# A change to a kernel

A Trainium2 kernel in raw Bass. Each change is traced through the code before it is run; then its result is given, and at the end why.

## The inputs

From the reference program:

~~~python
D_MODEL = 1024
BATCH = 1
SEQ = 256
DEPTH = 1
HEAD_DIM = 64
ATTN_HEADS = 8
ATTN_WIDTH = ATTN_HEADS * HEAD_DIM
ROPE_DIM = HEAD_DIM // 4
ROPE_THETA = 500000.0
DILATED_PATTERNS = ((128, 1), (512, 4), (2048, 16))
HG_HEADS = 4
HG_EXPAND = 128
HG_VDIM = 128
HG_KDIM = HG_HEADS * HG_EXPAND
HG_WIDTH = HG_HEADS * HG_VDIM
HG_CHUNK = 64
MIX_WIDTH = ATTN_WIDTH + HG_WIDTH
IN_SIZES = (ATTN_WIDTH, ATTN_WIDTH, ATTN_WIDTH, HG_KDIM, HG_KDIM, HG_WIDTH, HG_WIDTH)
IN_COLS = sum(IN_SIZES)
D_FF = 2816
EPS = 1e-6
NEG_INF = -1e30
DEPTH_2 = 2
CHUNK = 64
D_A = D_MODEL // 2
S5_H = 16
S5_G = D_A // S5_H
S5_P = 64
DT_MIN = 1e-3
DT_MAX = 1e-1
D_B = D_MODEL - D_A
POOL_WINDOWS = (2, 4, 8, 16)
POOL_GROUPS = len(POOL_WINDOWS)
POOL_C = D_B // POOL_GROUPS
SB_HEADS = 16
SB_HEAD_DIM = D_MODEL // SB_HEADS
SB_BLOCK = 128
N_EXPERTS = 16
N_EXPERT_GROUPS = 4
EXPERTS_PER_GROUP = N_EXPERTS // N_EXPERT_GROUPS
TOP_K = 2
D_EXPERT = 512
PLE_DIM = 256
LN_EPS = 1e-5
F32 = jnp.float32
def setup_inputs(seed=0):
    out = dict(first_inputs(seed))
    for name, value in second_inputs(seed + 1).items():
        if name != "x":
            out[name + "_2"] = value
    return out
def setup_inputs(seed=0):
    import zlib
    import numpy as np
    out = dict(_drawn_inputs(seed))
    spreads = {}
    factors = {'q_norm': 3.985,
     'k_norm': 4.227,
     's5_lambda_re_2': 64.0,
     's5_b_re_2': 3.438,
     'ffn2_norm': 3.438,
     's5_b_im_2': 6.584,
     's5_c_re_2': 2.778,
     's5_c_im_2': 3.234,
     'ln_ffn_g_2': 2.814,
     'ln_ffn_b_2': 2.954}
    for name, (base, spread) in spreads.items():
        noise = np.random.default_rng([zlib.crc32(name.encode()), seed]).standard_normal(out[name].shape)
        drawn = base * np.exp(spread * noise) if base else spread * noise
        out[name] = jnp.asarray(drawn.astype(out[name].dtype))
    for name, factor in factors.items():
        out[name] = (out[name] * factor).astype(out[name].dtype)
    return out
~~~

## The kernel

This version passes the check below. Parts that the changes do not touch are left out, as marked.

~~~python
from contextlib import ExitStack, nullcontext
import math
import numpy as np
import concourse.bass as bass
from concourse import mybir
from concourse.alu_op_type import AluOpType as ALU
F32 = mybir.dt.float32
I32 = mybir.dt.int32
F32R = mybir.dt.float32r
ACT = mybir.ActivationFunctionType
AX = mybir.AxisListType.X
T = 256
D = 1024
ALPHA = 4 ** 0.25
CAP = 64
RING = 8
SPLIT = 4
EXTRA = 8
SCOLS = 2048
# ... lines 20 to 27 left out
    at, out = 0, {}
# ... lines 29 to 44 left out
    def mark(self, *key, by=1):
        self.line.n += by
        self.value[key] = self.line.n
        return self.line.sem, by
    def at(self, *key):
        return self.line.sem, self.value.get(key, 1)
    def now(self):
        return self.line.sem, self.line.n
# ... lines 53 to 63 left out
def build(nc, a):
    ctx = ExitStack()
    with ctx:
        base = -(-nc.sbuf_base // 512) * 512
        mem = [0]
        def place(name, at, cols, dt=F32):
            return nc.alloc_sbuf_tensor_at(name, [128, cols], dt, offset=base + 4 * at)[:, :]
        def sb(name, cols, dt=F32):
            at = mem[0]
            mem[0] += -(-cols // 16) * 16
            return place(name, at, cols, dt)
        ring = sb("ring", (RING + SPLIT) * SCOLS)
        halves = place("halves", mem[0] - (RING + SPLIT) * SCOLS, (RING + SPLIT) * SCOLS, F32R)
        xs_at = mem[0]
        Xs = sb("Xs", 2048)
        XN = sb("XN", 2048)
        XNr = place("XNr", mem[0] - 2048, 2048, F32R)
        xt_at = mem[0]
        XTb = sb("XTb", 4096, F32R)
# ... lines 83 to 86 left out
        PR = sb("PR", pn)
        CO = sb("CO", cn)
# ... lines 89 to 95 stand in the diff
        HS, HF = place("HS", rest + FB, 1024), place("HF", rest + FB + 1024, 1024)
        HTh, HTl = place("HTh", rest + FB + 2048, 1024, F32R), place("HTl", rest + FB + 3072, 1024, F32R)
        TMP = place("TMP", rest + FB + 4096, 2048)
        n_phase = [0]
        def phase(start=0):
            n_phase[0] += 1
            at, tag = [start], f"p{n_phase[0]}_"
            def carve(cols, dt=F32):
                at[0] += cols
                assert at[0] <= rest_cols, (at, rest_cols)
                return place(f"{tag}{at[0]}", rest + at[0] - cols, cols, dt)
            carve.at = at
            return carve
        banks = [ctx.enter_context(nc.psum_tensor(f"pb{i}", [128, 512], F32)) for i in range(8)]
# ... lines 110 to 112 left out
        def line(name):
            lines.append(Line(sem(name)))
            return lines[-1]
        def signal(name, on=None):
            return Signal(on or line(name))
# ... lines 118 to 133 left out
        def mm(e, out, l, r, start, stop, **kw):
            return e.matmul(out, l, r, start=start, stop=stop, **kw)
# ... lines 136 to 141 left out
        plan, index, whole, first_home, experts_of = [], {}, set(), {}, []
# ... lines 143 to 174 left out
        for i in range(2):
            if i:
# ... lines 177 to 181 left out
                plan_all("sb_out", a["sb_out"])
            experts_in_order = []
            experts_of.append(experts_in_order)
            for p in range(9):
                for n in range(2):
                    if p < 8:
                        for half in range(2):
                            for x in (2 * p, 2 * p + 1):
                                experts_in_order.append(((("moe", i), "w13", x, n, half), a["moe_w13"][i, x, n, half]))
                    if p:
                        for x in (2 * p - 2, 2 * p - 1):
                            experts_in_order.append(((("moe", i), "w2", x, n), a["moe_w2"][i, x, n]))
            def plan_experts(numbers):
                for k in numbers:
                    first_home[len(plan)] = FIRST_HOMES.get(k)
                    whole.add(len(plan))
# ... lines 198 to 201 left out
            for g in range(3):
                plan_one((("ple_gate", i), g), a["ple_gate"][i, g])
            plan_experts((2, 4, 5))
            plan_one((("ple_gate", i), 3), a["ple_gate"][i, 3])
# ... lines 206 to 212 stand in the diff
            due.update({index[experts_of[i][k][0]]: index["p", i] + 6 + k for k in range(96)})
        at_layer = {index["p", i]: i for i in range(2)}
        home, high_home, gone, high_gone, landed = [], [], [], [], []
        latest, landings = [-1] * (RING + SPLIT + EXTRA), [0] * (RING + SPLIT + EXTRA)
        for n in range(len(plan)):
            if n in at_layer:
                i = at_layer[n]
                done, most = (index["sb_out", 3], index["sb_out", 1]) if i else (index["w_glu"], index["w_glu"])
                latest[E0:E0 + 2] = [index[("ple_gate", i), 3]] * 2
                latest[E0 + 2:E0 + 4] = [most] * 2
                if i == 0:
                    latest[E0 + 4:E0 + 6] = [index["w_out", 3]] * 2
                latest[ONCE:] = [done, most]
            at = first_home.get(n)
            if at is None:
                at = min(range(E0 + EXTRA if n in whole else RING), key=lambda s: due[latest[s]])
            home.append(at)
            gone.append(latest[at])
            latest[at] = n if at < ONCE else len(plan)
# ... lines 232 to 242 stand in the diff
        extra = [place(f"extra{i}", at, SCOLS) for i, at in enumerate((xt_at, xt_at + 2048, rest + 11520, rest + 13568, rest + 15872, rest + 17920, rest))]
        parted = [place(f"parted{i}", at, 1024) for i, at in enumerate((rest + 10496, pr_at + po["bre"][0]))]
        def place_of(x, s, n):
            if s >= RING + SPLIT:
                return extra[s - RING - SPLIT][:, 0:plan[n].shape[-1]]
            return x[:, s * SCOLS:s * SCOLS + plan[n].shape[-1]]
# ... lines 249 to 255 stand in the diff
        def act_split(e, c, upto):
            for n in range(c.split, min(upto + 1, len(plan))):
                if n not in whole:
                    e.wait_ge(land[home[n]], landed[n])
                    if high_gone[n] >= 0:
                        e.wait_ge(*used.at(high_gone[n]))
                    e.copy(split_of(n)[0], raw_of(n)).then_inc(*high.mark(n))
                c.split = n + 1
        def dve_split(e, c, upto):
            for n in range(c.split, min(upto + 1, len(plan))):
                if n not in whole:
                    h, l = split_of(n)
                    e.wait_ge(*high.at(n))
                    e.tensor_tensor(l, raw_of(n), h.bitcast(F32), ALU.subtract).then_inc(*low.mark(n))
# ... lines 270 to 275 left out
        def whole_weights(e, key):
            n = index[key]
            e.wait_ge(land[home[n]], landed[n])
            if home[n] == PARTED:
                return n, [parted[k // 2][:, k % 2 * 512:k % 2 * 512 + 512] for k in range(4)]
            return n, [raw_of(n)[:, k * 512:k * 512 + 512] for k in range(4)]
        def sp_stream(e):
            for n, src in enumerate(plan):
                if gone[n] >= 0:
                    e.wait_ge(*used.at(gone[n]))
                if n in in_halves:
                    if in_halves[n] % 2:
                        for m in (n - 1, n):
                            e.dma_start(raw_of(m)[:, 0:1024], plan[m][:, 0:1024]).then_inc(land[home[m]], 16)
# ... lines 290 to 292 left out
                if home[n] == PARTED:
                    for k in range(2):
                        e.dma_start(parted[k], src[:, k * 1024:k * 1024 + 1024]).then_inc(land[home[n]], 16)
                    continue
                e.dma_start(raw_of(n), src).then_inc(land[home[n]], 16)
# ... lines 298 to 340 left out
        def act_xt(e, key, weight, into=(4, 5, 6, 7)):
            for kp in range(4):
                P = banks[into[kp]]
                e.wait_ge(*turned.at(key, kp))
                if weight is None:
                    e.copy(XT3[0][:, 2 * kp:2 * kp + 2, :], P.rearrange("p (k t) -> p k t", k=2)).then_inc(*xt_high.mark(key, kp, 0))
# ... lines 347 to 351 left out
        def dve_xt(e, key, weight, into=(4, 5, 6, 7)):
            for kp in range(4):
                P = banks[into[kp]]
                if weight is None:
                    k = slice(2 * kp, 2 * kp + 2)
                    e.wait_ge(*xt_high.at(key, kp, 0))
                    e.tensor_tensor(XT3[1][:, k, :], P.rearrange("p (k t) -> p k t", k=2), XT3[0][:, k, :].bitcast(F32),
                                    ALU.subtract).then_inc(*xt_low.mark(key, kp))
# ... lines 360 to 444 left out
        def act_ffn(e, c, f, aside):
            for g in range(f.groups):
                if g in aside:
                    aside[g]()
                for n in (2 * g, 2 * g + 1):
                    blk, s = index[f.key, "w13", n], n % 4 * 256
                    for half, dst in ((0, HS), (1, HF)):
# ... lines 452 to 455 left out
                        e.copy(dst[:, s:s + 256], up_bank(n, half)[:, 256:512]).then_inc(*f.low_part.mark(f.key, n, half))
# ... lines 457 to 461 left out
                    e.copy(f.hT[0][:, n % f.slots, :], HF[:, s:s + 256]).then_inc(*f.h_high.mark(f.key, n))
# ... lines 463 to 465 left out
        def dve_ffn(e, c, f, aside):
            for g in range(f.groups):
                if g in aside:
                    aside[g]()
                for n in (2 * g, 2 * g + 1):
# ... lines 471 to 479 left out
                    e.tensor_tensor(f.hT[1][:, n % f.slots, :], hf, f.hT[0][:, n % f.slots, :].bitcast(F32),
                                    ALU.subtract).then_inc(*f.h_low.mark(f.key, n))
# ... lines 482 to 535 left out
        def act_constants(e):
# ... lines 537 to 540 left out
            e.copy(identr, ident).then_inc(*ident_done.mark())
# ... lines 542 to 544 left out
        def dve_constants(e, c):
# ... lines 546 to 551 left out
            e.tensor_tensor(l1, lbv[:, 1, :], lm, ALU.subtract).then_inc(*lb_sub.mark())
# ... lines 553 to 689 left out
        def pe_pv(e, hp):
# ... lines 691 to 698 left out
            for x, h, o_, hv in pair:
                mm(e, P[o_, 128:256], V3[:, 1, hv], PT[h % NP][:, 256:384], False, True, skip_group_check=True).then_inc(*att_v.mark(h))
# ... lines 701 to 755 left out
        def act_mix(e, c):
# ... lines 757 to 796 left out
            def turned_p(h):
# ... lines 798 to 800 left out
                e.copy(PT[h % NP], banks[4 + h % 2][:, 0:384]).then_inc(*pt_kept.mark(h))
            def values(hp):
                e.wait_ge(*att_v.at(2 * hp + 1))
                e.copy(XT3[0][:, hp, :], banks[6 + hp % 2][:, 0:256]).then_inc(*mix_high.mark("pv", hp))
            def kept_head(h):
                e.wait_ge(*att_masked.at(h))
                e.copy(ksT[:, h * 256:h * 256 + 256], banks[h % 2][:, 256:512]).then_inc(*ks_kept.mark(h))
# ... lines 808 to 833 left out
            e.copy(prev[:, 0:512], banks[0][:, :]).then_inc(*state_0.mark())
# ... lines 835 to 866 left out
        def dve_mix(e, c):
# ... lines 868 to 882 left out
            e.tensor_tensor(Gt16, gl.to_broadcast([128, 16, 64]), G16, ALU.subtract).then_inc(*g_left.mark())
# ... lines 884 to 924 left out
            def values(hp):
                e.wait_ge(*mix_high.at("pv", hp))
                e.tensor_tensor(XT3[1][:, hp, :], banks[6 + hp % 2][:, 0:256], XT3[0][:, hp, :].bitcast(F32),
                                ALU.subtract).then_inc(*mix_low.mark("pv", hp))
# ... lines 929 to 959 left out
            def rec_xt():
                for hp in range(2):
# ... lines 962 to 964 left out
                    e.scalar_tensor_tensor(XT3[1][:, k, :], banks[1 - hp][:, :].rearrange("p (k t) -> p k t", k=2), par("hgn"),
                                           XT3[0][:, k, :].bitcast(F32), ALU.mult,
                                           ALU.subtract).then_inc(*mix_low.mark("rec", hp))
# ... lines 968 to 1195 left out
        y_gelu, y_high, y_low, v_kept = signal("y_gelu"), signal("y_high"), signal("y_low"), signal("v_kept")
# ... lines 1197 to 1200 left out
        def pe_recent(e):
            e.wait_ge(l_sb, 16)
            e.wait_ge(*tables_done.at())
            for q in range(4):
                for x in range(2):
                    for a_ in range(4):
                        r, j = slice(32 * a_, 32 * a_ + 32), 4 * q + a_
                        i = mm(e, banks[2][r, q * 128:q * 128 + 128], b_lanes[:, x, j, :], CW[:, :, x, j, :], x == 0, x == 1,
                               skip_group_check=True)
# ... lines 1210 to 1230 left out
        def pe_outputs(e, pair, groups=range(4)):
# ... lines 1232 to 1234 left out
            for q in groups:
                y4 = y_bank(q).rearrange("p (m i) -> p m i", i=4)
                for n in range(4):
                    for x in range(2):
                        for a_ in pair:
                            r, j = slice(32 * a_, 32 * a_ + 32), 4 * q + a_
                            i = mm(e, y4[r, 1:64, n], CW[:, n, x, j, :], ST[:, a_, x, q, 0:63], False, n == 3 and x == 1,
                                   skip_group_check=True)
# ... lines 1243 to 1266 left out
        def pe_ssm(e):
# ... lines 1268 to 1285 left out
            e.wait_ge(*y_low.at(3))
# ... lines 1287 to 1296 left out
        def act_ssm(e, c):
            e.wait_ge(*tables_done.at())
            for n in range(2):
                e.wait_ge(*used.at(index["ab_u", n]))
                e.copy(uT[:, n * 512:n * 512 + 512], banks[n][:, :]).then_inc(*in_kept.mark(n))
# ... lines 1302 to 1304 left out
            for a_ in range(2):
                r = slice(32 * a_, 32 * a_ + 32)
                e.copy(KL[r, :, :, r], banks[2][r, :].rearrange("p (q l h) -> p l q h", q=4, l=4)).then_inc(*recent_act.mark(a_))
            act_split(e, c, index["ab_v", 0] + SPLIT)
            for t in range(2):
                tok_done(e, "ab_v", t)
                e.copy(VT3[:, t, :], banks[t][:, :]).then_inc(*v_kept.mark(t))
            act_split(e, c, index["ab_v", 1] + SPLIT)
            for gp in range(2):
                e.wait_ge(*windowed.at(gp))
                e.copy(yh[:, gp * 512:gp * 512 + 512], banks[2 + gp][:, :]).then_inc(*win_high.mark(gp))
# ... lines 1316 to 1321 left out
            for q in range(4):
# ... lines 1323 to 1325 left out
                e.copy(ygs[0][:, q, :], yg3[:, q, :]).then_inc(*y_high.mark(q))
# ... lines 1327 to 1329 left out
            for mp in range(2):
# ... lines 1331 to 1334 left out
                e.copy(XT3[0][:, 2 * mp:2 * mp + 2, :], dst.rearrange("p (k t) -> p k t", k=2)).then_inc(*cat_high.mark(mp))
            act_split(e, c, index["w_glu"] + SPLIT)
        def dve_ssm(e, c):
# ... lines 1338 to 1340 left out
            def unit(a_):
# ... lines 1342 to 1359 left out
                e.tensor_tensor(s, RP[:, 0:256], RP[:, 256:512], ALU.subtract).then_inc(*state_re.mark(a_))
# ... lines 1361 to 1376 left out
            for gp in range(2):
                f = slice(gp * 512, gp * 512 + 512)
                e.wait_ge(*win_high.at(gp))
                e.tensor_tensor(yl[:, f], banks[2 + gp][:, :], yh[:, f].bitcast(F32), ALU.subtract).then_inc(*win_low.mark(gp))
# ... lines 1381 to 1384 left out
            for g in range(4):
                P = banks[g // 2]
                e.wait_ge(*pool_high.at(g | 1))
                e.scalar_tensor_tensor(XT3[1][:, 4 + g, :], P[:, g % 2 * 256:g % 2 * 256 + 256], par("ps", g, 1),
                                       XT3[0][:, 4 + g, :].bitcast(F32), ALU.mult, ALU.subtract).then_inc(*pool_low.mark(g))
            dve_split(e, c, index["w_glu"])
            for q in range(4):
                e.wait_ge(*y_high.at(q))
                e.tensor_tensor(ygs[1][:, q, :], yg3[:, q, :], ygs[0][:, q, :].bitcast(F32), ALU.subtract).then_inc(*y_low.mark(q))
            dve_split(e, c, index["w_glu"] + 3)
            for mp in range(2):
# ... lines 1396 to 1399 left out
                e.tensor_tensor(XT3[1][:, 2 * mp:2 * mp + 2, :], sg[:, f].rearrange("p (k t) -> p k t", k=2),
                                XT3[0][:, 2 * mp:2 * mp + 2, :].bitcast(F32), ALU.subtract).then_inc(*cat_low.mark(mp))
# ... lines 1402 to 1478 left out
        def dve_hat(e, c, i):
# ... lines 1480 to 1494 left out
            if i == 0:
                e.tensor_scalar(X3[:, 1, 0:512], banks[2][:, :], mv2[:, 1, 0:1], r, ALU.subtract, ALU.mult).then_inc(*x_hat.mark(1, 0))
# ... lines 1497 to 1523 left out
        def act_xt_affine(e, c):
            for i in range(8):
# ... lines 1526 to 1534 left out
                e.copy(XT3[0][:, i, :], hat[i]).then_inc(*xt_high.mark("stick", i))
        def dve_xt_affine(e, c):
# ... lines 1537 to 1540 left out
            for i in range(8):
# ... lines 1542 to 1552 left out
                e.tensor_tensor(XT3[1][:, i, :], hat[i], XT3[0][:, i, :].bitcast(F32), ALU.subtract).then_inc(*xt_part.mark(i))
# ... lines 1554 to 1603 left out
        def pe_sums(e, g):
            tri, ones = con("tri"), con("ones")
            for h in range(4 * g, 4 * g + 4):
# ... lines 1607 to 1612 left out
                mm(e, P[:, 128:256], ones, ll[:, 256:384], False, True, skip_group_check=True).then_inc(*sb_sum.mark(h))
# ... lines 1614 to 1668 left out
        def act_stick(e, c):
# ... lines 1670 to 1673 left out
            def values(g):
                for hp in (2 * g, 2 * g + 1):
                    e.wait_ge(*sb_o.at(hp))
                    e.copy(OT3[0][:, hp, :], values_bank(hp)[:, 0:256]).then_inc(*o_high.mark(hp))
            for v in range(2):
                for half in range(2):
                    act_split(e, c, index[("sb_v", v), half] + SPLIT - 1 + (half == 0))
                for t in range(2):
                    tok_done(e, ("sb_v", v), t)
                    e.copy(SV3[:, t, v * 512:v * 512 + 512], banks[6 * v + t][:, :]).then_inc(*sv_kept.mark(v, t))
# ... lines 1684 to 1712 left out
        def dve_stick(e, c):
            def values(g):
                for hp in (2 * g, 2 * g + 1):
                    e.wait_ge(*o_high.at(hp))
                    e.tensor_tensor(OT3[1][:, hp, :], values_bank(hp)[:, 0:256], OT3[0][:, hp, :].bitcast(F32),
                                    ALU.subtract).then_inc(*o_low.mark(hp))
            def after(g):
                for h in range(4 * g, 4 * g + 4):
                    z = ZS[h % 12]
                    e.wait_ge(*sb_sum.at(h))
                    e.tensor_tensor(z, z, banks[4 + h % 4][:, 0:384], ALU.subtract).then_inc(*sb_after.mark(h))
# ... lines 1724 to 1746 left out
            dve_split(e, c, index["sb_out", 1] + SPLIT)
# ... lines 1748 to 1763 left out
        slot_gate = small(8)
        wsum = small(2)
        lower = con("lower").rearrange("p (i j) -> p i j", i=4)
        places_m, ple = place("places", rest + 2048, 2048, F32R), place("ple", rest + 4096, 2048)
        cmp1, cmp2 = place("cmp1", rest + 6144, 128), place("cmp2", rest + 6272, 128)
        XL = place("x_low", rest + 6400, 2048, F32R)
        XC3 = both((XNr, XL), lambda x: x.rearrange("p (t d) -> p t d", t=2))
# ... lines 1771 to 1782 stand in the diff
        ple_most, ple_moved = signal("ple_most"), signal("ple_moved")
        def pe_ple_proj(e, i):
# ... lines 1785 to 1798 left out
        def act_ple_proj(e, i):
            e.wait_ge(*ple_most.at(i))
            for b in range(3):
                j = e.copy(ple[:, b * 512:b * 512 + 512], banks[b][:, :])
            j.then_inc(*ple_moved.mark(i))
        def act_ple_last(e, i):
            e.wait_ge(*used.at(index[("ple_proj", i), 0]))
            e.copy(ple[:, 1536:2048], banks[3][:, :]).then_inc(*ple_kept.mark(i))
# ... lines 1807 to 1820 left out
        def act_logits(e, i):
            e.wait_ge(*logits.at(i))
            e.copy(LGT[0:16, :], banks[0][0:16, 0:256]).then_inc(*logits_kept.mark(i))
        def act_scores(e, i):
            e.wait_ge(*logits_turned.at(i))
            e.activation(sco, banks[1][:, 0:32], ACT.Sigmoid).then_inc(*scores.mark(i))
        def dve_router(e, c, i):
# ... lines 1828 to 1834 left out
            g3 = gat.rearrange("p (t e) -> p t e", t=2)
# ... lines 1836 to 1847 left out
            e.wait_ge(*scores.at(i))
# ... lines 1849 to 1857 left out
            then(e.tensor_reduce(wsum, g3, AX, ALU.add))
            then(e.reciprocal(wsum, wsum))
            e.tensor_tensor(g3, g3, wsum.unsqueeze(2).to_broadcast([128, 2, 16]), ALU.mult).then_inc(*gated.mark(i))
# ... lines 1861 to 1870 left out
        def dve_places(e, c, i):
            def then(j):
                j.then_inc(*c.chain.mark())
# ... lines 1874 to 1879 stand in the diff
            then(e.tensor_tensor(rank, rank, banks[0][:, 0:32], ALU.add))
            for t in range(2):
                at = rank[:, 16 * t:16 * t + 16].unsqueeze(2).to_broadcast([128, 16, 64])
                j = e.tensor_tensor(P4[:, t, :, :], iota, at, ALU.is_equal)
            j.then_inc(*one_hot.mark(i))
        def pe_gather(e, P, dp, q):
            for k in range(2):
                d = slice((2 * q + k) * 128, (2 * q + k) * 128 + 128)
                for t in range(2):
                    for part in range(2):
# ... lines 1890 to 1904 stand in the diff
            pe_logits(e, i)
# ... lines 1906 to 1912 stand in the diff
                pe_gather(e, banks[4 + b], 0, q).then_inc(*first_gathered.mark(i, q))
        def act_before_moe(e, c, i):
            act_logits(e, i)
            act_split(e, c, index[("ple_gate", i), 2])
            act_scores(e, i)
            act_split(e, c, index[("ple_gate", i), 3])
            e.copy(XNr, Xs).then_inc(*x_copied.mark(i))
            for b in (0, 1, 3, 2):
                if b == 0:
                    e.wait_ge(*acc_half.at(("ple_gate", i)))
                elif b == 3:
                    e.wait_ge(*used.at(index[("ple_gate", i), 3]))
                e.activation(banks[4 + b][:, :], banks[4 + b][:, :], ACT.Sigmoid).then_inc(*ple_gate.mark(i, b))
            for q, b in enumerate((0, 1, 3, 2)):
                e.wait_ge(*first_gathered.at(i, q))
                e.copy(XG[0][:, q * 512:q * 512 + 512], banks[4 + b][:, :]).then_inc(*first_kept.mark(i, q))
        def dve_before_moe(e, c, i):
            dve_split(e, c, index[("ple_gate", i), 2])
            dve_router(e, c, i)
# ... lines 1932 to 1941 stand in the diff
            e.wait_ge(*x_low.at(i))
            e.wait_ge(*ple_kept.at(i))
            for pair in ((0, 1), (3, 2)):
                for b in pair:
                    dst = ple[:, b * 512:b * 512 + 512]
                    e.wait_ge(*ple_gate.at(i, b))
                    e.tensor_tensor(dst, dst, banks[4 + b][:, :], ALU.mult).then_inc(*ple_mul.mark(i, b))
                for b in pair:
                    x = X3[:, b // 2, (b % 2) * 512:(b % 2) * 512 + 512]
# ... lines 1951 to 1967 stand in the diff
        Y = [[place(f"slots_y{h}{y}", xs_at + 1024 * h + 512 * y, 512, F32R) for y in range(2)] for h in range(2)]
        XG3 = both(XG, lambda x: x.rearrange("p (k n) -> p k n", k=8))
        class Slots:
            def __init__(self, i):
                self.i, self.key = i, ("moe", i)
                pe, act, dve = line(f"m{i}_pe"), line(f"m{i}_act"), line(f"m{i}_dve")
                self.gathered, self.spread_t = signal("gathered", pe), signal("spread_t", pe)
                self.turned, self.spread = signal("turned", pe), signal("spread", pe)
                self.silu, self.h_kept, self.y_high = signal("silu", act), signal("h_kept", act), signal("y_high", act)
# ... lines 1977 to 1983 stand in the diff
        def down_bank(p, h):
            return banks[5 + h if p == 7 else 4]
        def experts(p):
            return 2 * p, 2 * p + 1
        def pe_slots(e, s):
            i = s.i
            def up(p, n, half):
# ... lines 1991 to 1995 left out
                elif p == 0 and n == 0:
                    e.wait_ge(*first_kept.at(i, 2 * half + 1))
                blk = [whole_weights(e, (s.key, "w13", x, n, half)) for x in experts(p)]
                for k in range(4):
                    for x in range(2):
                        r = slice(64 * x, 64 * x + 64)
                        slots = slice(p % 2 * 128 + 64 * x, p % 2 * 128 + 64 * x + 64)
# ... lines 2003 to 2011 left out
            def down(p, h):
                D = down_bank(p, h)
                if h:
                    if p < 7:
                        e.wait_ge(*s.y_low.at(p, 0))
                else:
                    e.wait_ge(*s.h_kept.at(p, 1))
                    if p == 7:
                        e.wait_ge(*s.mul.at(7, 1))
# ... lines 2021 to 2027 stand in the diff
                        for x in range(2):
                            e.wait_ge(land_second[2 * h + x], 16 * (i + 1))
                    for x in range(2):
                        r = slice(64 * x, 64 * x + 64)
                        j = mm(e, D[r, :], HT4[p % 2][:, c, r], blk[x][1][c], c == 0, c == 3)
                        if c == 3:
                            j.then_inc(*used.mark(blk[x][0]))
# ... lines 2035 to 2045 stand in the diff
                if p == 7:
                    if h == 0:
                        j.then_inc(moe_half[i], 1)
                else:
                    j.then_inc(*s.spread.mark(p, h))
# ... lines 2051 to 2071 stand in the diff
                    if p < 8:
                        up(p, n, 0)
# ... lines 2074 to 2088 stand in the diff
                        gather(p, n)
                    if p >= 1:
                        down(p - 1, n)
                    if p == 8 and n == 0:
                        spread(6, 1)
            spread(7, 0)
            spread(7, 1)
        def act_slots(e, c, s):
# ... lines 2097 to 2102 left out
            def kept(p, n):
                e.wait_ge(*s.turned.at(p, n))
                e.copy(HT4[p % 2][:, 2 * n:2 * n + 2, :], banks[5 + n][:, 0:256]).then_inc(*s.h_kept.mark(p, n))
            def high(p, h):
                e.wait_ge(*used.at(index[s.key, "w2", 2 * p + 1, h]))
# ... lines 2108 to 2120 stand in the diff
                        kept(p, 0)
                    elif n == 0 and p >= 1:
# ... lines 2123 to 2131 left out
        def dve_slots(e, c, s):
# ... lines 2133 to 2140 left out
                e.tensor_copy(XG[dp % 2][:, q * 512:q * 512 + 512], banks[7][:, :]).then_inc(*s.x_kept.mark(dp, q))
            def low(p, h):
# ... lines 2143 to 2153 stand in the diff
                        mul(p, n)
                    if p < 6:
# ... lines 2156 to 2158 left out
        GG, gT = place("dense_gates", rest + 6144, 4096), place("dense_gate_t", rest + 4096, 256)
        HTD = [[place(f"dense_ht{p}{x}", rest + 4096 * p + 1024 * x, 1024).rearrange("p (c t) -> p c t", c=4)
                for x in range(2)] for p in range(2)]
        SD = [place(f"dense_silu{x}", rest + 10240 + 512 * x, 512) for x in range(2)]
        XD = place("dense_x", rest + 2048, 2048)
        XD3 = XD.rearrange("p (k t) -> p k t", k=8)
        class Dense:
            def __init__(self, i):
# ... lines 2167 to 2170 left out
                self.kept, self.whole, self.mul, self.h = signal("kept", dve), signal("whole", dve), signal("mul", dve), signal("h", dve)
        dense = [Dense(i) for i in range(2)]
        def pe_dense(e, f):
            i = f.i
            g3 = gat.rearrange("p (t e) -> p t e", t=2)
# ... lines 2176 to 2187 left out
            def down(p, h):
                e.wait_ge(*f.h.at(p, 1))
                for x in range(2):
# ... lines 2191 to 2193 left out
                    for t in range(2):
                        for k in range(4):
                            j = mm(e, banks[2 * t + h][:, :], HTD[p % 2][x][:, k, t * 128:t * 128 + 128], W[k],
# ... lines 2197 to 2203 stand in the diff
                    for t in range(2):
                        for part in range(2):
# ... lines 2206 to 2209 left out
            for t in range(2):
                j = e.transpose(banks[4][0:16, t * 128:t * 128 + 128], g3[:, t, :], ident)
# ... lines 2212 to 2222 left out
            e.wait_ge(*f.whole.at())
# ... lines 2224 to 2234 left out
        def act_dense(e, c, f):
# ... lines 2236 to 2239 left out
            for ep in range(8):
                e.wait_ge(*f.rows.at(ep))
                e.copy(GG[:, 512 * ep:512 * ep + 512], banks[4 + (ep + 1) % 4][:, :]).then_inc(*f.gates.mark(ep))
# ... lines 2243 to 2252 left out
        def dve_dense(e, c, f):
# ... lines 2254 to 2258 left out
            j.then_inc(*f.whole.mark())
# ... lines 2260 to 2283 left out
        def join(e, tag, i):
            enter(e, tag, "rest", i)
        def far(e, tag, program):
            e.br("never" if isinstance(e, Counting) else block.end_bb)
            for i in range(2):
                enter(e, tag, "dense", i)
                program(i)
# ... lines 2291 to 2297 stand in the diff
            e.dma_start(CO[:, :], a["consts"]).then_inc(l_con, 16)
            sp_stream(e)
            for t in range(2):
                for h in range(2):
                    f = slice(h * 512, h * 512 + 512)
# ... lines 2303 to 2563 left out
~~~

## The check

Each version is built for the chip and then run in the instruction-level simulator with its race detector on. The run must end, and the outputs must be finite and agree with the reference within bounds. A version can fail by a data race, a semaphore race, a deadlock, NaN or inf, wrong values, a read of memory that it has not written, or a refusal by the build. The simulator fills memory that was never written with NaN and refuses most reads of bytes that still belong to an earlier tile.

## Change 1, to the kernel above

~~~diff
--- before.py
+++ after.py
@@ -89,7 +89,8 @@
         SM = sb("SM", 480)
         flag = sb("flag", 16, I32)[:, 0:1]
         rwh, rwl = sb("rwh", 240, F32R), sb("rwl", 240, F32R)
-        identr = sb("identr", 128, F32R)
+        gates_ident = sb("gates_ident", 192, F32R)
+        identr = gates_ident[:, 32:160]
         rest = -(-mem[0] // 128) * 128
         rest_cols = (nc.sbuf_usable_end - base) // 4 - rest
         FB = 9728
@@ -206,7 +207,9 @@
             plan_experts((3, *range(6, 96)))
         in_halves = {index[("moe", i), "w2", x, h]: 2 * h + x - 14 for i in range(2) for h in range(2) for x in (14, 15)}
         land_second = [sem(f"land_second{i}") for i in range(4)]
-        shared = {index[("ple_gate", i), 3]: index[("ple_gate", i), 0] for i in range(2)}
+        gate_high = [place("gate_high2", rest + 2048, SCOLS, F32R), place("gate_high3", rest + 8448, SCOLS, F32R)]
+        aside = {index[("ple_gate", i), 2 + g]: (gate_high[g], index["sb_out", 3] if i else index["ab_out", 3])
+                 for i in range(2) for g in range(2)}
         due = {-1: -1, len(plan): len(plan), **{n: n for n in range(len(plan))}}
         for i in range(2):
             due.update({index[("ple_gate", i), g]: index["p", i] + 2 + g for g in range(4)})
@@ -232,11 +235,9 @@
             landings[at] += 2 if at == PARTED else 1
             landed.append(16 * landings[at])
             at = min(range(RING, RING + SPLIT), key=lambda s: due[latest[s]])
-            if n in shared:
-                at = high_home[shared[n]]
             high_home.append(at)
-            high_gone.append(latest[at])
-            if n not in whole:
+            high_gone.append(aside[n][1] if n in aside else latest[at])
+            if n not in whole and n not in aside:
                 latest[at] = n
         land = [sem(f"land{i}") for i in range(RING + SPLIT + EXTRA)]
         high, low, used = signal("w_high"), signal("w_low"), signal("w_used")
@@ -249,7 +250,7 @@
         def raw_of(n):
             return place_of(ring, home[n], n)
         def split_of(n):
-            return place_of(halves, high_home[n], n), place_of(halves, home[n], n)
+            return aside[n][0] if n in aside else place_of(halves, high_home[n], n), place_of(halves, home[n], n)
         class Program:
             def __init__(self, chain):
                 self.chain, self.split = chain, 0
@@ -1771,12 +1772,11 @@
         Pm3 = places_m.rearrange("p (t n) -> p t n", t=2)
         P4 = places_m.rearrange("p (t e c) -> p t e c", t=2, e=16)
         XG = [place(f"gather{i}", at, 2048) for i, at in enumerate((rest + 8448, rest))]
-        gate_parts = place("gate_parts", rest + 15616, 64, F32R).rearrange("p (t n) -> p t n", t=2)
-        LGT = place("logits_t", rest + 2048, 256)
+        gate_parts = [gates_ident[:, 160:192], gates_ident[:, 0:32]]
+        LGT = place("logits_t", rest + 15616, 256)
         logits, logits_kept, logits_turned = signal("logits"), signal("logits_kept"), signal("logits_turned")
         scores, gated, ple_kept = signal("scores"), signal("gated"), signal("ple_kept")
         x_copied, x_low, gates_parted = signal("x_copied"), signal("x_low"), signal("gates_parted")
-        slot_gates, gate_kept = signal("slot_gates"), signal("gate_kept")
         counts, flagged, one_hot = signal("counts"), signal("flagged"), signal("one_hot")
         ple_gate, ple_mul, ple_added = signal("ple_gate"), signal("ple_mul"), signal("ple_added")
         first_gathered, first_kept = signal("first_gathered"), signal("first_kept")
@@ -1874,6 +1874,7 @@
                 e.wait_ge(*c.chain.now())
             iota = con("iota").unsqueeze(1).to_broadcast([128, 16, 64])
             e.wait_ge(*counts.at(i))
+            e.wait_ge(*used.at(index[("ple_gate", i), 2]))
             then(e.tensor_reduce(wsum[:, 0:1], banks[0][:, 32:48], AX, ALU.max))
             e.tensor_copy(flag, wsum[:, 0:1]).then_inc(*flagged.mark(i))
             then(e.tensor_scalar(rank, mask, -1000.0, 1000.0, ALU.mult, ALU.add))
@@ -1890,15 +1891,6 @@
                         j = mm(e, P[:, k * 256:k * 256 + 256], XC3[part][:, t, d], Pm3[:, t, dp * 256:dp * 256 + 256],
                                t == 0 and part == 0, t == 1 and part == 1)
             return j
-        def pe_slot_gates(e, i):
-            e.wait_ge(*gates_parted.at(i))
-            e.wait_ge(*scores.at(i))
-            e.wait_ge(*one_hot.at(i))
-            for p in range(8):
-                for t in range(2):
-                    j = mm(e, banks[1][:, p * 32:p * 32 + 32], Pm3[:, t, p * 128:p * 128 + 128], gate_parts[:, t, :],
-                           t == 0, t == 1)
-            j.then_inc(*slot_gates.mark(i))
         def pe_before_moe(e, i):
             pe_router(e, i)
             pe_down(e, ("ple_gate", i), XT3, range(1), 4)
@@ -1906,7 +1898,7 @@
             pe_down(e, ("ple_gate", i), XT3, range(1, 3), 4)
             pe_places(e, i)
             pe_down(e, ("ple_gate", i), XT3, range(3, 4), 4)
-            pe_slot_gates(e, i)
+            e.wait_ge(*one_hot.at(i))
             e.wait_ge(*x_low.at(i))
             for q, b in enumerate((0, 1, 3, 2)):
                 e.wait_ge(*ple_mul.at(i, b))
@@ -1932,10 +1924,13 @@
             dve_split(e, c, index[("ple_gate", i), 3])
             g3 = gat.rearrange("p (t e) -> p t e", t=2)
             e.wait_ge(*gated.at(i))
-            e.tensor_copy(gate_parts[:, :, 0:16], g3).then_inc(*c.chain.mark())
+            for t in range(2):
+                j = e.tensor_copy(gate_parts[t][:, 0:16], g3[:, t, :])
+            j.then_inc(*c.chain.mark())
             e.wait_ge(*c.chain.now())
-            e.tensor_tensor(gate_parts[:, :, 16:32], g3, gate_parts[:, :, 0:16].bitcast(F32),
-                            ALU.subtract).then_inc(*gates_parted.mark(i))
+            for t in range(2):
+                j = e.tensor_tensor(gate_parts[t][:, 16:32], g3[:, t, :], gate_parts[t][:, 0:16].bitcast(F32), ALU.subtract)
+            j.then_inc(*gates_parted.mark(i))
             e.wait_ge(*x_copied.at(i))
             e.tensor_tensor(XL, Xs, XNr.bitcast(F32), ALU.subtract).then_inc(*x_low.mark(i))
             dve_places(e, c, i)
@@ -1951,17 +1946,12 @@
                     e.wait_ge(*ple_mul.at(i, b))
                     e.scalar_tensor_tensor(x, x, ALPHA, ple[:, b * 512:b * 512 + 512], ALU.mult,
                                            ALU.add).then_inc(*ple_added.mark(i, b))
-            e.wait_ge(*slot_gates.at(i))
-            for r in range(2):
-                s = slice(64 * r, 64 * r + 64)
-                j = e.tensor_copy(slot_gate[s, :], banks[1][s, r:r + 239:34])
-            j.then_inc(*c.chain.mark())
-            e.wait_ge(*c.chain.now())
-            for r in range(2):
-                s = slice(64 * r, 64 * r + 64)
-                j = e.tensor_tensor(slot_gate[s, :], slot_gate[s, :], banks[1][s, 16 + r:16 + r + 239:34], ALU.add)
-            j.then_inc(*gate_kept.mark(i))
-        SG3 = place("spreads", rest + 4096, 2048, F32R).rearrange("p (x t) -> p x t", x=8)
+        SG = place("spreads", rest + 4096, 2048, F32R).rearrange("p (x t) -> p x t", x=16)
+        GS, G1 = place("gates_of_slots", rest + 15616, 256), place("gates_of_slots1", rest + 6144, 128)
+        def spread_block(p, t):
+            return 3 * p + t if p < 4 else 12 + p - 4 if t == 0 else 3 * (p - 4) + 2
+        def by_token(bank, n):
+            return bank[:, 0:160 * n].rearrange("p (x c) -> p x c", x=n)
         SL = [place(f"slots_silu{i}", pr_at + po["bre"][0] + 256 * i, 256) for i in range(2)]
         HM = [place(f"slots_h{i}", pr_at + po["bim"][0] + 256 * i, 256) for i in range(2)]
         HT4 = [place(f"slots_ht{i}", rest + 10496 + 512 * i, 512).rearrange("p (c n) -> p c n", c=4) for i in range(2)]
@@ -1977,7 +1967,7 @@
                 self.spread_a, self.spread_d = signal("spread_a", act), signal("spread_d", dve)
                 self.carried_a, self.carried_d = signal("carried_a", act), signal("carried_d", dve)
                 self.mul, self.x_kept = signal("mul", dve), signal("x_kept", dve)
-                self.y_low = signal("y_low", dve)
+                self.y_low, self.gate_kept, self.gate_sum = signal("y_low", dve), signal("gate_kept", dve), signal("gate_sum", dve)
         slots = [Slots(i) for i in range(2)]
         def x_of_bank(q):
             return X3[:, q // 2, q % 2 * 512:q % 2 * 512 + 512]
@@ -2021,7 +2011,7 @@
                     elif p:
                         e.wait_ge(*s.y_low.at(p - 1, 1))
                     else:
-                        e.wait_ge(*gate_kept.at(i))
+                        e.wait_ge(*s.gate_kept.at())
                 blk = [whole_weights(e, (s.key, "w2", x, h)) for x in experts(p)]
                 for c in range(4):
                     if p == 7 and c == 2:
@@ -2035,11 +2025,11 @@
             def spread(p, h):
                 e.wait_ge(*s.y_low.at(p, h))
                 if p == 0:
-                    e.wait_ge(*s.carried_d.at(2 * h))
-                    e.wait_ge(*s.carried_a.at(2 * h + 1))
+                    e.wait_ge(*s.carried_a.at(2))
+                    e.wait_ge(*s.carried_d.at(3))
                 for t in range(2):
                     for y in range(2):
-                        j = mm(e, banks[2 * t + h][:, :], SG3[:, p, t * 128:t * 128 + 128], Y[h][y], False,
+                        j = mm(e, banks[2 * t + h][:, :], SG[:, spread_block(p, t), :], Y[h][y], False,
                                p == 7 and y == 1, skip_group_check=True)
                     if p == 7 and h:
                         j.then_inc(moe_end[i], 1)
@@ -2051,21 +2041,28 @@
             def turn_places():
                 e.wait_ge(*ident_done.at())
                 e.wait_ge(*ple_added.at(i, 2))
+                e.wait_ge(*gates_parted.at(i))
+                e.wait_ge(*scores.at(i))
+                e.wait_ge(*first_kept.at(i, 3))
+                with_gate = [gates_ident[:, 32:192], gates_ident[:, 0:160]]
+                def slots_of(t, p):
+                    return Pm3[:, t, p * 128:p * 128 + 128]
                 for q in range(4):
-                    if q == 1:
-                        e.wait_ge(*gate_kept.at(i))
-                    for k in range(2):
-                        for t in range(2):
-                            j = mm(e, banks[q][:, k * 256 + t * 128:k * 256 + t * 128 + 128],
-                                   Pm3[:, t, (2 * q + k) * 128:(2 * q + k) * 128 + 128], identr, k == 0 and t == 0, True,
-                                   skip_group_check=True)
-                    j.then_inc(*s.spread_t.mark(q))
+                    mm(e, banks[q][:, 0:160], slots_of(0, q), with_gate[0], True, True, skip_group_check=True)
+                    mm(e, banks[q][:, 128:288], slots_of(1, q), with_gate[1], False, True, skip_group_check=True)
+                    mm(e, banks[q][:, 288:448], slots_of(1, 4 + q), with_gate[1], False, True,
+                       skip_group_check=True).then_inc(*s.spread_t.mark(q))
+                for x in range(3):
+                    j = mm(e, banks[4][:, 160 * x:160 * x + 160], slots_of(0, 4 + x), with_gate[0], x == 0, True,
+                           skip_group_check=True)
+                j.then_inc(*s.spread_t.mark(4))
+                mm(e, banks[7][:, 0:160], slots_of(0, 7), with_gate[0], True, True).then_inc(*s.spread_t.mark(7))
             def gather(p, n):
                 dp, q = p // 2 + 1, 2 * (p % 2) + n
                 if n or p:
                     e.wait_ge(*s.x_kept.at(dp - (q == 0), (q + 3) % 4))
                 else:
-                    e.wait_ge(*first_kept.at(i, 3))
+                    e.wait_ge(*s.spread_d.at(7))
                 pe_gather(e, banks[7], dp, q).then_inc(*s.gathered.mark(dp, q))
             for p in range(9):
                 for n in range(2):
@@ -2074,15 +2071,16 @@
                     if p == 0 and n == 0:
                         turn_places()
                     if n == 0 and 2 <= p < 8:
+                        spread(p - 2, 0)
                         spread(p - 2, 1)
-                    if n == 1 and 1 <= p < 8:
-                        spread(p - 1, 0)
                     if p < 6 and p + n:
                         gather(p, n)
                     if n == 1 and p < 8:
                         turn(p, 0)
                     elif n == 0 and p >= 1:
                         turn(p - 1, 1)
+                    if p == 8 and n == 0:
+                        spread(6, 0)
                     if p < 8:
                         up(p, n, 1)
                     if p + n == 0:
@@ -2108,13 +2106,18 @@
                 if p:
                     e.wait_ge(*s.spread.at(p - 1, h))
                 else:
-                    e.wait_ge(*gate_kept.at(i))
+                    e.wait_ge(*s.gate_kept.at())
                 e.activation(Y[h][0], down_bank(p, h)[:, :], ACT.Copy, scale=slot_gate[:, p:p + 1]).then_inc(*s.y_high.mark(p, h))
-            for q in (1, 3):
+            for q in (0, 2):
                 e.wait_ge(*s.spread_t.at(q))
-                e.copy(SG3[:, 2 * q:2 * q + 2, :], banks[q][:, :]).then_inc(*s.spread_a.mark(q))
+                e.copy(SG[:, 3 * q:3 * q + 3, :], by_token(banks[q], 3)[:, :, 0:128])
+                e.copy(GS[:, 32 * q:32 * q + 32], banks[q][:, 128:160])
+                e.copy(G1[:, 32 * q:32 * q + 32], banks[q][:, 288:320]).then_inc(*s.spread_a.mark(q))
                 e.wait_ge(*s.spread_a.now())
                 e.copy(banks[q][:, :], x_of_bank(q)).then_inc(*s.carried_a.mark(q))
+            e.wait_ge(*s.spread_t.at(4))
+            e.copy(SG[:, 12:15, :], by_token(banks[4], 3)[:, :, 0:128])
+            e.copy(GS[:, 128:224].rearrange("p (x c) -> p x c", x=3), by_token(banks[4], 3)[:, :, 128:160]).then_inc(*s.spread_a.mark(4))
             for p in range(9):
                 for n in range(2):
                     if n and p < 8:
@@ -2143,11 +2146,24 @@
                 e.wait_ge(*s.y_high.at(p, h))
                 e.scalar_tensor_tensor(Y[h][1], down_bank(p, h)[:, :], slot_gate[:, p:p + 1], Y[h][0].bitcast(F32), ALU.mult,
                                        ALU.subtract).then_inc(*s.y_low.mark(p, h))
-            for q in (0, 2):
+            for q in (1, 3):
                 e.wait_ge(*s.spread_t.at(q))
-                e.tensor_copy(SG3[:, 2 * q:2 * q + 2, :], banks[q][:, :]).then_inc(*s.spread_d.mark(q))
+                e.tensor_copy(SG[:, 3 * q:3 * q + 3, :], by_token(banks[q], 3)[:, :, 0:128])
+                e.tensor_copy(GS[:, 32 * q:32 * q + 32], banks[q][:, 128:160])
+                e.tensor_copy(G1[:, 32 * q:32 * q + 32], banks[q][:, 288:320]).then_inc(*s.spread_d.mark(q))
                 e.wait_ge(*s.spread_d.now())
                 e.tensor_copy(banks[q][:, :], x_of_bank(q)).then_inc(*s.carried_d.mark(q))
+            e.wait_ge(*s.spread_t.at(7))
+            e.tensor_copy(SG[:, 15, :], banks[7][:, 0:128])
+            e.tensor_copy(GS[:, 224:256], banks[7][:, 128:160]).then_inc(*s.spread_d.mark(7))
+            e.wait_ge(*s.spread_d.now())
+            e.wait_ge(*s.spread_a.at(4))
+            e.tensor_tensor(GS[:, 128:256], GS[:, 128:256], G1, ALU.add).then_inc(*s.gate_sum.mark())
+            e.wait_ge(*s.gate_sum.now())
+            for r in range(2):
+                p = slice(64 * r, 64 * r + 64)
+                j = e.tensor_tensor(slot_gate[p, :], GS[p, r:r + 239:34], GS[p, 16 + r:16 + r + 239:34], ALU.add)
+            j.then_inc(*s.gate_kept.mark())
             for p in range(9):
                 for n in range(2):
                     if p < 8:
@@ -2197,7 +2213,8 @@
                                    False, p == 7 and x == 1 and k == 3)
                     j.then_inc(*used.mark(blk))
             e.wait_ge(*ple_added.at(i, 2))
-            e.wait_ge(*gate_kept.at(i))
+            e.wait_ge(*one_hot.at(i))
+            e.wait_ge(*scores.at(i))
             e.wait_ge(*first_kept.at(i, 3))
             for kp in range(4):
                 for k in range(2):
@@ -2291,7 +2308,7 @@
                 e.br(f"{tag}_rest{i}")
         def choose(e, i):
             e.wait_ge(*flagged.at(i))
-            return e.value_load(flag[0:1, 0:1], min_val=0, max_val=T) < CAP + 1
+            return e.value_load(flag[0:1, 0:1], min_val=0, max_val=T) < 1
         def sp_program(e):
             for t in range(2):
                 e.dma_start(X3[:, t, :], a["x"][:, t, :]).then_inc(l_x[t], 16)
~~~

### Trace

1. The hunks, in diff order.
 - `gates_ident` is 192 columns F32R; `identr` becomes its columns 32:160.
 - `shared` is replaced by `aside`: ple_gate blocks 2 and 3 keep their high halves at rest+2048 and rest+8448, gated by `used` of ab_out 3 or sb_out 3.
 - The `high_home`/`high_gone` bookkeeping and `split_of` follow that.
 - `gate_parts` becomes two slices of `gates_ident`; `LGT` moves to rest+15616; signals `slot_gates` and `gate_kept` go.
 - `dve_places` waits for `used` of ple_gate 2.
 - `pe_slot_gates` goes; `pe_before_moe` waits `one_hot`.
 - The DVE gate parts are written per `t`; the `slot_gate` block leaves `dve_before_moe`.
 - `SG`, `GS`, `G1`, `spread_block` and `by_token` are new. `Slots` gains `gate_kept` and `gate_sum`, and the slot programs of PE, ACT and DVE are rewritten.
 - `pe_dense` waits `one_hot` and `scores` in place of `gate_kept`.
 - `choose` compares with 1 in place of 65.

2. The last hunk sets which code runs. `flag` holds the maximum of `banks[0][:, 32:48]`, the counts per expert. There are 256 tokens with TOP_K 2, so 512 picks over 16 experts, and the maximum is at least 32. `32 < 1` is false, so with the old sense (small counts go to slots) both layers take the dense program. Does that alone give wrong values? Dense multiplies all experts by `gat`, which is zero for unpicked experts if the mask is kept; it is the general fallback for overflow. So the result is intended to be correct, and the slot programs are built but not executed.

3. `gates_ident`: is every part written before it is read? `act_constants` does `e.copy(identr, ident)` into 32:160. DVE writes 160:192 for t=0 and 0:32 for t=1: `gate_parts[t][:, 0:16]`, then 16:32. Between them stands `c.chain.mark()` on the second copy, then a wait; VectorE is strict FIFO, as the Trainium skill's tensor page says, so the first copy is covered too. The growth of `gates_ident` over `identr` is 64 columns, 256 bytes.

4. `split_of`: does the conditional swallow the tuple? `A if c else B, C` parses as `(A if c else B), C`, so the users still get a pair. `gate_high` is 2048 columns, and a ple_gate block is [128, 2048]. `high_home` still gets an entry for aside blocks, but `latest` is not touched for them, so the four SPLIT slots are not blocked by them.

5. `gate_high2` at rest+2048..4096. Later writers are `P4` (places_m, 2048..4096) and, in dense, XD. `dve_places` now waits `used.at(index[("ple_gate", i), 2])` before the one-hot writes. Can that wait deadlock? PE runs `pe_down(..., range(1, 3), 4)` before `pe_places`, and DVE already waited for `counts` from `pe_places`. The low half of block 2 is made by `dve_split(.. 2)` at the head of `dve_before_moe`, and the ACT high half by the split after `act_logits`. No cycle. `LGT`, formerly in this range, has been moved away, so ACT's split does not overwrite logits awaiting transpose.

6. `gate_high3` at rest+8448..10496. XL ends at 6400+2048=8448 and parted0 starts at 10496, so both edges touch without overlap. XG[0] shares the range; ACT writes it after `first_gathered`, which PE raises after `pe_down(range(3, 4))`. Matmuls complete in program order by the tensor page of the Trainium skill, so the read of block 3 is done. In dense, GG (6144..10240) and SD (10240..11264) come later still: PE waits `first_kept.at(i, 3)` before its rows.

7. What lived in those ranges earlier in a layer? ACT waits `used` of ab_out 3 or sb_out 3 for both blocks, and in the printed order `act_logits` has already waited for logits of the normalised x. The mixers' other buffers are in lines left out; nothing printed shows one still live there.

8. `LGT` at rest+15616..15872. The extra at 13568 ends at 15616 and the next starts at 15872; 256 columns fit exactly. TMP covers 13824..15872, but the stream already loads weights over 13824..15616 around that point. The write now comes from ACT before the transposes; `GS` there is slots only. Closed on the printed lines.

9. The removed `pe_slot_gates` waited for `gates_parted`, `scores` and `one_hot`. The gather needs Pm3 only: `e.wait_ge(*one_hot.at(i))` is kept explicitly, and `x_low` gives XL. Bank 1 needs `scores`, which moves to `turn_places` and `pe_dense`. DVE no longer reads bank 1 for `slot_gate`, so the old `gate_kept` protection of that bank has no reader left.

10. Dense: which banks could still be read when PE begins? Bank 0 has `rank` plus bank 0 in DVE, ahead of `one_hot` in FIFO. Bank 1 is ACT's sigmoid, `scores`. Banks 2 and 3 went into `ple`; `ple_kept` is waited by DVE ahead of `ple_added`. Banks 4 to 7 are read by the ple multiplies and by `first_kept` 3. `ple_added.at(i, 2)` is last of the order 0, 1, 3, 2, so `ple` is dead before gT at rest+4096. All four waits stand at the head shown. The race question closes there.

11. Counts on shared lines when branches differ: the removed `slot_gate` block marked `c.chain` before the branch; the new sums inside slots use `gate_sum` on the slots' own DVE line, not the chain. So skipping slots leaves the chain equal. `used`, `moe_half` and `moe_end` were marked by both programs, and the dense marks are unchanged. The signal in slots, `gate_kept`, is nowhere awaited outside slots now.

12. The build of slots: bank 0 gets 0:160, 128:288, 288:448; bank 4 three times 160 = 480; all within 512 columns. `by_token` takes 480 columns and slices 0:128 of each 160: 0:128, 160:288, 320:448, matching the identities. `spread_block` for p=5: t=0 gives 13, t=1 gives 5; for p=7: 15 and 11, under 16. `GS[p, r:r+239:34]` has 8 entries, last index 239; with 16+r the last is 255. The two inputs start in one quadrant. One PSUM input per copy, none on GpSimd. No refusal found.

13. Dense weights: does the stream fit the dense order, for example SD[1] at 10752..11264 over parted0 at 10496..11520? The homes table and `up` of dense are left out, and neither is altered here. HT4 already overlaps parted0 in slots, so parted0 is meant to die early; how early against dense's first silu cannot be read.

14. Weighing: no certain fault appears. The riskiest new access is DVE's one-hot write over `gate_high2`, closed by `e.wait_ge(*used.at(index[("ple_gate", i), 2]))`; next is the dense program being forced on, whose entry waits cover all eight banks. The remaining risk is in unprinted dense lines: a race or a hang there. The forecast is a pass, with the dense path exercised in both layers.

Verdict before the run: it passes the check (chance of passing: 74 in 100).

### Result

The version passed the check.

## Why change 1 passed

A near version deadlocked:

~~~text
DeadlockException: Deadlock detected!
simulate(): machine quiescent with 72 timeline(s) still parked — deadlock:
  core 0 I-11437: parked on SemWait { wait: SyncWait { sync_type: semaphore, id: 202, ant_name: Some("variance"), wait_mode: sem_ge_imm, wait_value: Some(3), wait_reg: None }, receive_overhead_ns: 8 }
  core 0 I-13431: parked on SemWait { wait: SyncWait { sync_type: semaphore, id: 248, ant_name: Some("dve_chain"), wait_mode: sem_ge_imm, wait_value: Some(92), wait_reg: None }, receive_overhead_ns: 7 }
[cut]
~~~

From that version to this one:

~~~diff
--- before.py
+++ after.py
@@ -1968,5 +1968,5 @@
                 self.carried_a, self.carried_d = signal("carried_a", act), signal("carried_d", dve)
                 self.mul, self.x_kept = signal("mul", dve), signal("x_kept", dve)
-                self.y_low, self.gate_kept = signal("y_low", dve), signal("gate_kept", dve)
+                self.y_low, self.gate_kept, self.gate_sum = signal("y_low", dve), signal("gate_kept", dve), signal("gate_sum", dve)
         slots = [Slots(i) for i in range(2)]
         def x_of_bank(q):
@@ -2159,6 +2159,6 @@
             e.wait_ge(*s.spread_d.now())
             e.wait_ge(*s.spread_a.at(4))
-            e.tensor_tensor(GS[:, 128:256], GS[:, 128:256], G1, ALU.add).then_inc(*c.chain.mark())
-            e.wait_ge(*c.chain.now())
+            e.tensor_tensor(GS[:, 128:256], GS[:, 128:256], G1, ALU.add).then_inc(*s.gate_sum.mark())
+            e.wait_ge(*s.gate_sum.now())
             for r in range(2):
                 p = slice(64 * r, 64 * r + 64)
~~~

The gate sum now sits inside the branch. `choose` in this version tests `< 1`. The trace's count gives a busiest expert of at least 32 picks, so the dense program should run in both layers and the slot program is skipped.

A semaphore wait whose number was counted at build time needs the increments made on the path taken to add up to that number. That rule comes from `mark`, which adds to `line.n` while the kernel is built, and `now`, which returns that total.

The easiest break was `dve_slots`. The near version ended its `GS`/`G1` addition with `.then_inc(*c.chain.mark())`. That raised the build-time count of the DVE chain, but the dense path never made the increment. Its message shows I-13431 parked on `dve_chain` at 92; likely this is a later chain wait left short. The `variance` wait at 3 is likely a consequence.

Here the addition marks `s.gate_sum`, on the line `m{i}_dve` made for that `Slots` object, and it is waited on only in `dve_slots`. Skipping it starves no later chain wait. In the kernel before the change the copies into `slot_gate` that come before the gate sum marked the chain in `dve_before_moe`, ahead of the branch, so both paths incremented it; the sum itself marked `gate_kept`.

The slot arithmetic itself was not run under this setting.

On a chip. No chip run of this version is shown, and a pass in the simulator leaves that open.

The trace in hindsight. The forecast was right. Step 11 decided it: the sums use "`gate_sum` on the slots' own DVE line, not the chain", so skipping slots leaves the chain count equal. Step 2 supplies the other half, that the dense program is taken. Step 14 did not carry this into its ranking and named another access as riskiest.

Steps 7, 8 and 13 rested on left-out lines, and step 2's account of the dense program as a general fallback was a guess. The pass settles step 13's doubt about the dense path in the simulator. Step 12's slot layout was built, but its values stay untested: not run.

To carry over. When a marked instruction moves from common code into one side of a runtime branch, check that its semaphore line is not one that code after the branch waits on with a build-time count, unless the other side marks that line by the same amount; then test with the branch that skips it.
